# A change to a kernel

A Trainium2 kernel in Tile. Each change is traced through the code before it is run; then its result is given, and at the end why.

## The inputs

From the reference program:

~~~python
D_MODEL = 1024
BATCH = 1
SEQ = 2048
DEPTH = 1
CHUNK = 64
N_MIXERS = 2
CONV_WIDTH = 3
N_HEADS = 16
HEAD_DIM = D_MODEL // N_HEADS
LEFT_CHUNKS = 8
BAND = (LEFT_CHUNKS + 1) * CHUNK
MAX_REL_DIST = 256
N_REL = 2 * MAX_REL_DIST + 1
D_FF = (((8 * D_MODEL + 2) // 3 + 255) // 256) * 256
N_CONV_LAYERS = (DEPTH + N_MIXERS - 1) // N_MIXERS
N_ATTN_LAYERS = DEPTH // N_MIXERS
N_ADA = 6
RMS_EPS = 1e-6
NEG_INF = -1e30
kernel_name = "hybrid_conv_chunkattn_sandwich_adaln"
_drawn_inputs = setup_inputs
def setup_inputs(seed: int = 0) -> dict:
    key = jax.random.key(seed)
    ks = jax.random.split(key, 14)
    f32 = jnp.float32
    sd = D_MODEL ** -0.5
    x = jax.random.normal(ks[0], (BATCH, SEQ, D_MODEL), f32)
    c = jax.random.normal(ks[1], (BATCH, D_MODEL), f32)
    ada_w = jax.random.normal(ks[2], (DEPTH, D_MODEL, N_ADA * D_MODEL), f32) * (0.5 * sd)
    ada_b = jax.random.normal(ks[3], (DEPTH, N_ADA * D_MODEL), f32) * 0.02
    norm_gains = 1.0 + 0.02 * jax.random.normal(ks[4], (DEPTH, 4, D_MODEL), f32)
    conv_w_in = jax.random.normal(ks[5], (N_CONV_LAYERS, D_MODEL, 3 * D_MODEL), f32) * sd
    conv_w = jax.random.normal(ks[6], (N_CONV_LAYERS, CONV_WIDTH, D_MODEL), f32) * (CONV_WIDTH ** -0.5)
    conv_w_out = jax.random.normal(ks[7], (N_CONV_LAYERS, D_MODEL, D_MODEL), f32) * sd
    attn_w_qkv = jax.random.normal(ks[8], (N_ATTN_LAYERS, D_MODEL, 3 * D_MODEL), f32) * sd
    attn_rel_bias = jax.random.normal(ks[9], (N_ATTN_LAYERS, N_HEADS, N_REL), f32) * 0.1
    attn_w_out = jax.random.normal(ks[10], (N_ATTN_LAYERS, D_MODEL, D_MODEL), f32) * sd
    ffn_w_gate_up = jax.random.normal(ks[11], (DEPTH, D_MODEL, 2 * D_FF), f32) * sd
    ffn_w_down = jax.random.normal(ks[12], (DEPTH, D_FF, D_MODEL), f32) * (D_FF ** -0.5)
    return {"x": x, "c": c, "ada_w": ada_w, "ada_b": ada_b, "norm_gains": norm_gains,
            "conv_w_in": conv_w_in, "conv_w": conv_w, "conv_w_out": conv_w_out,
            "attn_w_qkv": attn_w_qkv, "attn_rel_bias": attn_rel_bias, "attn_w_out": attn_w_out,
            "ffn_w_gate_up": ffn_w_gate_up, "ffn_w_down": ffn_w_down}
def setup_inputs(seed=0):
    import zlib
    import numpy as np
    out = dict(_drawn_inputs(seed))
    spreads = {}
    factors = {'norm_gains': 3.769}
    for name, (base, spread) in spreads.items():
        noise = np.random.default_rng([zlib.crc32(name.encode()), seed]).standard_normal(out[name].shape)
        drawn = base * np.exp(spread * noise) if base else spread * noise
        out[name] = __import__('jax').numpy.asarray(drawn.astype(out[name].dtype))
    for name, factor in factors.items():
        out[name] = (out[name] * factor).astype(out[name].dtype)
    return out
~~~

## The kernel

This version passes the check below. Parts that the changes do not touch are left out, as marked.

~~~python
from contextlib import ExitStack
from functools import partial
import numpy as np
import concourse.bass as bass
import concourse.tile as tile
from concourse import mybir
from concourse._compat import with_exitstack
F32 = mybir.dt.float32
F32R = mybir.dt.float32r
AF = mybir.ActivationFunctionType
ALU = mybir.AluOpType
P = 128
D = 1024
T = 2048
FF = 2816
KD = D // P
NF = FF // P
FH = NF // 2
EPS = 1e-6
CH = 512
NU = 2
SUBS = ((0, 4), (4, 4), (8, 3))
LEAD = 3
WHOLE, BLOCKS, SUMS, HIGH, LOW = 5, 9, 7, 5, 4
NBIG, NWP, NRAW, NTMP, NRB = 16, 7, 13, 9, 2
VB, VG, VW, VC = 0, 48, 80, 104
FEATURES = {"P1": "A11", "P2": "A12", "P3": "S4", "P4": "A22", "P5": "S1", "P6": "S2", "P7": "S3"}
LEAD_TURN = ("P1", "P2", "P7", "P6", "P5", "P3", "P4")
OPEN_TURN = ("P1", "P7", "P2", "P6", "P5", "P3", "P4")
STEP_TURN = ("P1", "P2", "P6", "P5", "P3", "P7", "P4")
# ... lines 31 to 46 left out
):
    nc = tc.nc
    class Engine:
        def __init__(self, engine):
            self.engine = engine
        def __getattr__(self, op):
            f = getattr(self.engine, op)
            def emit(*args, **kwargs):
                return tc.keep_in_program_order(f(*args, **kwargs))
            return emit
    V, A, PE, G, SP = map(Engine, (nc.vector, nc.scalar, nc.tensor, nc.gpsimd, nc.sync))
    const = ctx.enter_context(tc.tile_pool(name="const", bufs=1))
    bigs, pairs, raws, sb = (ctx.enter_context(tc.tile_pool(name=n, bufs=1)) for n in ("bigs", "pairs", "raws", "sb"))
    dram = ctx.enter_context(tc.tile_pool(name="dram", bufs=1, space=bass.MemoryType.DRAM))
    ps = ctx.enter_context(tc.tile_pool(name="ps", bufs=1, space=bass.MemoryType.PSUM))
    def big(name, dt=F32):
        return bigs.tile([P, 4, CH], dt, tag="big", bufs=NBIG, name=name)
    def raw(name):
        return raws.tile([P, CH], F32, tag="raw", bufs=NRAW, name=name)
    def pair(name):
        return pairs.tile([P, 2, CH], F32, tag="wp", bufs=NWP, name=name)
    def tmp(name):
        return sb.tile([P, CH + 2], F32, tag="tmp", bufs=NTMP, name=name)
    def small(n, name):
        return sb.tile([P, n], F32, tag="small", bufs=16, name=name)
    def bank(name):
        return ps.tile([P, CH], F32, tag="mm", bufs=8, name=name)
    now = [0]
    waiting = []
    def later(slots, f):
        waiting.append((now[0] + slots, len(waiting), f))
    def run(gen):
        def step():
            n = next(gen, None)
            if n is not None:
                later(n, step)
        step()
    def due():
        while True:
            ready = [w for w in waiting if w[0] <= now[0]]
            if not ready:
                return
            for w in sorted(ready, key=lambda w: w[:2]):
                waiting.remove(w)
                w[2]()
    def spare_bank():
        s = slots[min(int(now[0]), len(slots) - 1)]
        return s.ph.kind in ("in", "gu") or s.op not in ("P1", "P2")
    vt = const.tile([P, 112 + 24], F32, name="vt")[:, :112]
    A.dma_start(vt, vec)
    ident = const.tile([P, P], F32, name="ident")
    c_half = [tmp(f"c1_{h}")[:, :CH] for h in range(2)]
    for h in range(2):
        A.dma_start(c_half[h], c_row[:, h * CH : (h + 1) * CH].to_broadcast((P, CH)))
    A.dma_start(ident, eye)
    one = const.tile([P, P], F32, name="one")
    V.memset(one, 1.0)
    mean = const.tile([P, 1], F32, name="mean")
    V.memset(mean, 1.0 / D)
    mhalf = const.tile([P, 4], F32, name="mhalf")
    V.memset(mhalf, -0.5)
    carry = const.tile([P, KD, 2], F32, name="carry")
    V.memset(carry, 0.0)
    cact = const.tile([P, KD], F32, name="cact")
    A.activation(cact, vt[:, VC : VC + KD], AF.Silu)
    V.tensor_scalar(vt[:, VG : VG + 4 * KD], vt[:, VG : VG + 4 * KD], -0.5, None, ALU.mult)
    mA = [const.tile([P, KD], F32, name=f"mA{i}") for i in range(2)]
    mB = [const.tile([P, KD], F32, name=f"mB{i}") for i in range(2)]
    mG = [const.tile([P, KD], F32, name=f"mG{i}") for i in range(2)]
    def col(t, k):
        return t[:, k : k + 1]
    def columns(row, r, n=4):
        A.copy(r[0:1, : n * P], row[0:1, : n * P])
        for c in range(n):
            PE.transpose(row[:, c : c + 1], r[0:1, c * P : (c + 1) * P], ident[0:1, 0:1])
    def mods_later(ms, pace):
        s2 = {(m, h): sb.tile([P, KD], F32, tag="ms", bufs=4, name=f"ms{m}_{h}") for m in ms for h in range(2)}
        for h in range(2):
# ... lines 125 to 129 left out
            def load(i, half=half, todo=todo, tiles=tiles):
                if i < len(todo):
                    m, n = todo[i]
                    tiles[i] = raw(f"ada{m}_{half.start}_{n}")
                    SP.dma_start(tiles[i], ada[m - 1, n][:, half])
# ... lines 135 to 137 left out
            yield pace
            A.activation(row, row, AF.Silu)
            load(2)
            yield pace
# ... lines 142 to 161 left out
    def root(v, name):
        p, t = small(4, name + "p"), small(4, name + "t")
        G.tensor_tensor(p, v, mhalf, ALU.pow)
        yield 1
        q = sb.tile([P, 4], F32, tag="q", bufs=8, name=name + "q")
        V.tensor_tensor(t, p, p, ALU.mult)
        V.tensor_tensor(t, t, v, ALU.mult)
        V.scalar_tensor_tensor(q, t, -3.0, p, ALU.add, ALU.mult)
        return q
    def at_once(gen):
        while True:
            try:
                next(gen)
            except StopIteration as e:
                return e.value
    def diagonal(q, name):
        dg = tmp(name + "d")
        for t in range(4):
            V.tensor_scalar(dg[:, t * P : (t + 1) * P], ident, q[:, t : t + 1], None, ALU.mult)
        return dg
    def spread(dg, name):
        ps_ = bank(name + "b")
        PE.matmul(ps_, one, dg[:, :CH], start=True, stop=True)
        rb = sb.tile([P, CH], F32, tag="rb", bufs=NRB, name=name + "r")
        A.copy(rb, ps_)
        return rb
    def spread_later(q, name, put, lag=4):
        dg = diagonal(q, name)
        yield lag
        put(spread(dg, name))
    def norm_of_sums(acc, name):
        st = bank(name + "s")
        for t in range(4):
            PE.matmul(st[:, t : t + 1], acc[:, t * P : (t + 1) * P], mean, start=True, stop=True)
        v = small(4, name + "v")
        V.tensor_scalar(v, st[:, :4], EPS, None, ALU.add)
        yield 1
        return (yield from root(v, name))
    def norm_of_rows(g, name, put):
        s = [small(4, f"{name}a{i}") for i in range(2)]
        for t in range(4):
            for i in range(2):
                xr = raw(f"xr{g}{t}{i}")
                r0 = g * CH + t * P
                SP.dma_start(xr, x[r0 : r0 + P, i * CH : (i + 1) * CH])
                yield 2
                A.activation(xr, xr, AF.Square, scale=1.0 / 32.0, accum_out=s[i][:, t : t + 1])
        yield 1
        v = small(4, name + "v")
        V.tensor_tensor(v, s[0], s[1], ALU.add)
        V.tensor_scalar(v, v, EPS, None, ALU.add)
        yield 1
        q = yield from root(v, name)
        yield 1
        yield from spread_later(q, name, put)
    def scratch(shape, name):
        return dram.tile(shape, F32, name=name)
    ops = ("A11", "A12", "A22", "S1", "S2", "S3", "S4")
    y_d = [{o: scratch([P, 4, CH], f"y{u}{o}") for o in ops} for u in range(NU)]
    act_d = [{o: scratch([P, FH, CH], f"act{u}{o}") for o in ops} for u in range(NU)]
    z_d = [[scratch([P, KD, CH], f"z{u}{c}") for c in range(2)] for u in range(NU)]
    x1_d = [[scratch([P, KD, CH], f"x1{u}{c}") for c in range(2)] for u in range(NU)]
    z2_d = [[scratch([P, KD, CH], f"z2{u}{c}") for c in range(2)] for u in range(NU)]
    weights = {"in": w_in, "out": w_out, "gu": w_gu, "down": w_down}
    kept = {}
    def width(kind, grp):
        return P * (SUBS[grp // 4][1] if kind == "down" else 4)
    def load_block(kind, grp, b):
        n = width(kind, grp)
        t = raw(f"{kind}{grp}b{b}")
        SP.dma_start(t[:, :n], weights[kind][grp, b][:, :n])
        return t[:, :n]
    class Blocks:
        NEEDS = {"P1": ("11",), "P2": ("21",), "P7": ("12", "22"), "P6": ("12", "22", "11+")}
        AFTER = {"P5": ("P2", "P6")}
        FROM = {"11": 0, "12": 1, "22": 2, "21": 3, "11+": 0}
        def __init__(self, kind, grp, opening=False):
            self.kind, self.grp, self.b, self.split, self.summed = kind, grp, {}, {}, set()
            self.opening = opening
        def load(self, op):
            for i in self.NEEDS.get(op, ()):
                if i not in self.b:
                    self.b[i] = load_block(self.kind, self.grp, self.FROM[i])
        def sum(self, op):
            b = self.b
            if op in ("P7", "P6") and "T3" not in self.summed:
                self.summed.add("T3")
                E = V if self.kind == "in" and self.opening else G
                E.tensor_tensor(b["12"], b["22"], b["12"], ALU.subtract)
            if op == "P6":
                G.tensor_tensor(b["11+"], b["12"], b["11+"], ALU.add)
            if op == "P5":
                G.tensor_tensor(b["21"], b["21"], b["11+"], ALU.subtract)
                G.tensor_tensor(b["11+"], b["22"], b["11+"], ALU.subtract)
        def operand(self, op):
            return self.b[{"P1": "11", "P2": "21", "P3": "22", "P4": "21", "P5": "11+", "P6": "11+", "P7": "12"}[op]]
    class Between(Blocks):
        TURN = ("P1", "P3", "P5", "P2", "P7", "P6", "P4")
        NEEDS = {"P1": ("11",), "P3": ("22",), "P5": ("12",), "P2": ("21",)}
        AFTER = {"P5": ("P1",), "P6": ("P5",), "P4": ("P2",)}
        def sum(self, op):
            b = self.b
            if op == "P5":
                V.tensor_tensor(b["11"], b["12"], b["11"], ALU.subtract)
            elif op == "P7":
                V.tensor_tensor(b["12"], b["22"], b["12"], ALU.subtract)
            elif op == "P6":
                V.tensor_tensor(b["11"], b["22"], b["11"], ALU.subtract)
            elif op == "P4":
                V.tensor_tensor(b["21"], b["21"], b["11"], ALU.subtract)
        def operand(self, op):
            return self.b[{"P1": "11", "P3": "22", "P5": "11", "P2": "21", "P7": "12", "P6": "11", "P4": "21"}[op]]
    class Single:
        AFTER = {}
        def __init__(self, kind, grp, cols):
            self.kind, self.grp, self.cols = kind, grp, cols
        def load(self, op):
            self.t = raw(f"{self.kind}{self.grp}{op}")[:, : self.cols.stop - self.cols.start]
            if op in ("P1", "P2", "P3"):
                src = weights[self.kind][self.grp, {"P1": 0, "P2": 3, "P3": 2}[op]]
            else:
                src = kept[self.kind, self.grp, op]
            SP.dma_start(self.t, src[:, self.cols])
        def sum(self, op):
            pass
        def operand(self, op):
            return self.t
    def sums_later(kind, grps, pace):
        for grp in grps:
            n = width(kind, grp)
            def done(op, t, grp=grp, n=n):
                kept[kind, grp, op] = scratch([P, CH], f"k{kind}{grp}{op}")
                later(3, lambda: A.dma_start(kept[kind, grp, op][:, :n], t))
            b11, b12 = (load_block(kind, grp, b) for b in (0, 1))
            yield pace
            b22 = load_block(kind, grp, 2)
            yield pace
            G.tensor_tensor(b11, b12, b11, ALU.subtract)
            done("P5", b11)
            b21 = load_block(kind, grp, 3)
            yield pace
            G.tensor_tensor(b12, b22, b12, ALU.subtract)
            done("P7", b12)
            yield pace
            G.tensor_tensor(b22, b22, b11, ALU.subtract)
            done("P6", b22)
            yield pace
            G.tensor_tensor(b21, b21, b22, ALU.subtract)
            done("P4", b21)
            yield pace
    class Weight:
        def __init__(self, kind, grp, op, of, keep=False, ks=None):
            self.kind, self.grp, self.op, self.of, self.keep = kind, grp, op, of, keep
            self.key = (kind, grp, op)
            self.n = width(kind, grp)
            if ks:
                self.n = len(ks) * P
                self.of = Single(kind, grp, slice(ks[0] * P, (ks[-1] + 1) * P))
            elif of:
                of.split[op] = self
        def whole(self):
            if self.of is None:
                self.w = pair(f"{self.kind}{self.grp}{self.op}k")
                SP.dma_start(self.w[:, :, : self.n], kept[self.key][:, :, : self.n])
        def blocks(self):
            if self.of:
                self.of.load(self.op)
        def sums(self):
            if self.of:
                for op in self.of.AFTER.get(self.op, ()):
                    advance("low", self.of.split[op].place)
                self.of.sum(self.op)
        def high(self):
            if self.of:
                self.t = self.of.operand(self.op)
                self.w = pair(f"{self.kind}{self.grp}{self.op}")
                A.copy(self.w[:, 0, : self.n].bitcast(F32R), self.t)
        def low(self):
            if self.of:
                w, n = self.w, self.n
                V.tensor_tensor(w[:, 1, :n].bitcast(F32R), self.t, w[:, 0, :n], ALU.subtract)
                if self.keep:
                    kept[self.key] = scratch([P, 2, CH], f"k{self.kind}{self.grp}{self.op}")
                    later(2, lambda: A.dma_start(kept[self.key][:, :, :n], w[:, :, :n]))
    class Phase:
        def __init__(self, kind, u):
            self.kind, self.u, self.name = kind, u, f"{kind}{u}"
            self.A = {}
            if kind == "in":
                self.groups = [(f, j) for j in ((0, 1, 2, 3), (1, 2, 0, 3))[u] for f in ("c", "C", "b")]
            elif kind == "gu":
                self.groups = [("g", f + FH * i) for f in range(FH) for i in range(2)]
            else:
                self.groups = [("z", i) for i in range(4)]
            self.state = [Group(self, n, *g) for n, g in enumerate(self.groups)]
    class Slot:
        def __init__(self, ph, n, op, sub=0):
# ... lines 359 to 361 left out
            if ph.kind == "down":
                self.key, self.ks, subs = sub, range(SUBS[sub][1]), len(SUBS)
            elif ph.kind == "out" and op in ("P1", "P2"):
                self.ks, subs = (range(3), range(3, 4))[sub], 2
            self.first, self.last = sub == 0, sub == subs - 1
# ... lines 367 to 370 left out
    def resident(ph):
        turn = OPEN_TURN if ph.name == "in0" else LEAD_TURN
        s = [Slot(ph, n, op) for op in turn for n in range(LEAD)]
        for n in range(LEAD, len(ph.groups)):
            s += [Slot(ph, n, "P1"), Slot(ph, n, "P2")]
            if n > LEAD:
                s.append(Slot(ph, n - 1, "P3"))
            s += [Slot(ph, n, "P6"), Slot(ph, n, "P7")]
            if n > LEAD:
                s.append(Slot(ph, n - 1, "P4"))
            s.append(Slot(ph, n, "P5"))
        return s + [Slot(ph, n, "P3"), Slot(ph, n, "P4")]
    def lockstep(ph):
        if ph.kind == "down":
            turn = [("P1", 0), ("P1", 1), ("P2", 0), ("P2", 1), ("P1", 2), ("P2", 2)]
            turn += [(op, s) for op in STEP_TURN[2:] for s in range(len(SUBS))]
        else:
            turn = [("P1", 0), ("P2", 0), ("P1", 1), ("P2", 1)] + [(op, 0) for op in STEP_TURN[2:]]
        s = [Slot(ph, n, op, sub) for op, sub in turn for n in range(4)]
        if ph.last:
            s[-12:] = sorted(s[-12:], key=lambda x: (x.n, x.sub))
        return s
    class Group:
        def __init__(self, ph, n, what, i):
            self.ph, self.n, self.what, self.i = ph, n, what, i
            self.name = f"{ph.name}{what}{i}"
            self.done = set()
        def dst(self, c):
            if self.what == "z":
                tok, n = {"11": (0, self.i), "21": (1, self.i), "22": (1, self.i + 4)}[c]
                return self.ph.z(tok, n)
            if self.what == "g" and c != "22" and self.n != LEAD - 1:
                return self.act(c == "21")
            t = tmp(f"{self.name}_{c}")
            setattr(self, "t" + c, t)
            return t[:, 2:]
        def act(self, tok):
            k, pos = self.i % FH, 2 * (self.i // FH)
            if k not in self.ph.y:
                self.ph.y[k] = big(f"{self.ph.name}a{k}")
            return self.ph.y[k][:, pos + tok, :]
        def after(self, op):
            if op == "P1":
                self.c11 = self.dst("11")
                A.copy(self.c11, self.pa)
            elif op == "P2":
                V.tensor_tensor(self.c11, self.pb, self.c11, ALU.add)
                self.ready("11")
            elif op == "P6":
                self.c21 = self.dst("21")
                A.copy(self.c21, self.pa)
            elif op == "P5":
                self.c22 = self.dst("22")
                A.copy(self.c22, self.pa)
            elif op == "P4":
                V.tensor_tensor(self.c21, self.pd, self.c21, ALU.add)
                self.ready("21")
            elif op == "P3":
                self.ready("12")
            self.done.add(op)
            if op in ("P5", "P7") and {"P5", "P7"} <= self.done:
                V.tensor_tensor(self.c22, self.pd, self.c22, ALU.add)
                self.ready("22")
        def ready(self, c):
            self.done.add(c)
            getattr(self, "ready_" + self.what)(c)
        def ready_c(self, c, lower=0):
            ph, j = self.ph, self.i + lower
            if c == "12":
                t = self.t11
                V.tensor_tensor(t[:, 2:], self.pa, t[:, 2:], ALU.mult)
                V.tensor_copy(t[:, 0:2], carry[:, j, :])
                self.taps(t, j, 2 * (lower // 4))
            if {"21", "22"} <= self.done and c in ("21", "22"):
                t = self.t21
                V.tensor_tensor(t[:, 2:], t[:, 2:], self.t22[:, 2:], ALU.mult)
                V.tensor_copy(t[:, 0:2], self.t11[:, CH : CH + 2])
                V.tensor_copy(carry[:, j, :], t[:, CH : CH + 2])
                self.taps(t, j, 2 * (lower // 4) + 1)
        def ready_C(self, c):
            self.ready_c(c, 4)
        def taps(self, u, j, pos):
            ph = self.ph
            if self.i not in ph.y:
                ph.y[self.i] = big(f"{ph.name}y{self.i}")
            t = ph.y[self.i][:, pos, :]
            w = lambda tap: col(vt, VW + tap * KD + j)
            def rest():
                V.scalar_tensor_tensor(t, u[:, 1 : CH + 1], w(1), t, ALU.mult, ALU.add)
                V.scalar_tensor_tensor(t, u[:, 0:CH], w(0), t, ALU.mult, ALU.add)
            lag = 0.5 if self.n < LEAD else 1.5
            later(lag, lambda: A.activation(t, u[:, 2:], AF.Copy, scale=w(2)))
            later(lag + (0.5 if self.n < LEAD else 1), rest)
        def ready_b(self, c):
# ... lines 465 to 478 left out
        def ready_g(self, c):
            if c in ("11", "21"):
                t = self.c11 if c == "11" else self.c21
                later(2 if c == "11" else 1.5, lambda: A.activation(t, t, AF.Silu))
            elif c == "12":
                V.tensor_tensor(self.act(0), self.pa, self.c11, ALU.mult)
            if c == "21":
                later(2.5, self.last_g)
        def last_g(self):
            ph, k = self.ph, self.i % FH
            V.tensor_tensor(self.act(1), self.c21, self.c22, ALU.mult)
            if self.i >= FH:
                later(1, partial(store_operands, act_d[ph.u], k, ("A11", ph.y[k][:, 0, :]), ("A12", ph.y[k][:, 2, :])))
                run(sums(ph.y[k], act_d[ph.u], k, f"{self.name}s"))
# ... lines 493 to 511 left out
    def add_square(acc, key, z, name, E=G, lag=1):
        if key not in acc:
            acc[key] = tmp(name)
            A.activation(acc[key][:, :CH], z, AF.Square)
        else:
            sq = tmp(name)
            A.activation(sq[:, :CH], z, AF.Square)
            later(lag, lambda: E.tensor_tensor(acc[key][:, :CH], acc[key][:, :CH], sq[:, :CH], ALU.add))
    def store_operands(d, k, *os):
        for o, src in os:
            SP.dma_start(d[o][:, k, :], src)
    def sums(t, d, k, name):
        s1, s2, s4 = (tmp(f"{name}{i}")[:, :CH] for i in (1, 2, 4))
        store = partial(store_operands, d, k)
# ... lines 526 to 538 left out
        store(("S4", s4))
    def high(t, kn, name):
        hi = big(name + "h", F32R)
        A.copy(hi[:, :kn, :], t[:, :kn, :])
        return hi
    def low(t, hi, kn, name=None):
        lo = big(name + "l", F32R) if name else t.bitcast(F32R)
        V.tensor_tensor(lo[:, :kn, :], t[:, :kn, :], hi[:, :kn, :].bitcast(F32), ALU.subtract)
        return hi, lo
    def scaled(t, i, kk, rb, k4):
        V.scalar_tensor_tensor(t[:, k4, :], t[:, k4, :], col(mA[i], kk * 4 + k4), rb, ALU.mult, ALU.mult)
    def shifted(t, i, kk, k4):
        A.activation(t[:, k4, :], t[:, k4, :], AF.Identity, bias=col(mB[i], kk * 4 + k4))
    class Features:
        def __init__(self, ph, src, rb, i):
            self.ph, self.src, self.rb, self.i, self.t, self.hi = ph, src, rb, i, {}, {}
            self.place = {"a": (0, 0), "b": (0, 1), "c": (1, 0), "d": (1, 1)}
        def load(self, *keys):
            for key in keys:
                self.t[key] = big(f"{self.ph.name}{key}")
                self.src(self.t[key], *self.place[key])
        def scale(self, key, k4s=range(4)):
            tok, kk = self.place[key]
            for k4 in k4s:
                scaled(self.t[key], self.i, kk, self.rb[tok], k4)
        def shift(self, key, k4s=range(4)):
            for k4 in k4s:
                shifted(self.t[key], self.i, self.place[key][1], k4)
        def s3(self):
            t = self.t
            t["e"] = big(f"{self.ph.name}e")
            V.tensor_tensor(t["e"], t["a"], t["c"], ALU.subtract)
        def s1(self):
            V.tensor_tensor(self.t["c"], self.t["c"], self.t["d"], ALU.add)
        def s2(self):
            V.tensor_tensor(self.t["a"], self.t["c"], self.t["a"], ALU.subtract)
        def s4(self):
            V.tensor_tensor(self.t["b"], self.t["b"], self.t["a"], ALU.subtract)
        SOURCE = {"A11": "a", "A12": "b", "S3": "e", "S2": "a", "S1": "c", "S4": "b", "A22": "d"}
        def high(self, op):
            self.hi[op] = high(self.t[self.SOURCE[op]], 4, self.ph.name + op)
        def low(self, op):
            self.ph.A[op, 0] = low(self.t[self.SOURCE[op]], self.hi[op], 4, self.ph.name + op)
    def normalized(f, at, early):
# ... lines 583 to 596 left out
    def loaded(ph, slots, first):
        d = (y_d if ph.kind == "out" else act_d)[ph.u]
        tiles = {}
        for n, s in enumerate(slots):
            if s.n == 0:
# ... lines 602 to 607 left out
                def load(op=op, k0=k0, k=k, t=tiles[op, s.key], name=name):
                    if not t:
                        t[0] = big(name)
                    SP.dma_start(t[0][:, k, :], d[op][:, k0 + k.start : k0 + k.stop, :])
                def upper(k=k, t=tiles[op, s.key], name=name):
                    if len(t) < 2:
                        t[1] = big(name + "h", F32R)
                    A.copy(t[1][:, k, :], t[0][:, k, :])
                def lower(op=op, key=s.key, k=k, t=tiles[op, s.key]):
                    lo = t[0].bitcast(F32R)
                    V.tensor_tensor(lo[:, k, :], t[0][:, k, :], t[1][:, k, :].bitcast(F32), ALU.subtract)
                    ph.A[op, key] = t[1], lo
# ... lines 620 to 625 left out
    slots, first, own = [], {}, {}
    for ph in phases:
        ph.last = ph is phases[-1]
        own[ph.name] = s = resident(ph) if ph.kind in ("in", "gu") else lockstep(ph)
        ph.y, ph.parts, ph.acc, ph.tiles_done = {}, {}, {}, [0, 0]
        if slots and slots[-1].ph.kind in ("in", "gu"):
            first[ph.name] = len(slots) - 2
            slots[-2:] = s[:2] + slots[-2:] + s[2:]
# ... lines 634 to 637 left out
    def schedule(slot, f):
        events.setdefault(max(slot, 0), []).append(f)
    order, of = [], {}
    in_between = {"in0": [("gu", 0)], "in1": [("gu", g) for g in (1, 2)]}
    extra = {}
    for name, groups in in_between.items():
        extra[name] = [Weight(k, g, op, b, True) for k, g in groups for b in [Between(k, g)]
                       for op in Between.TURN]
    count = {}
    position = []
    for s in slots:
        ph = s.ph
        if ph.kind in ("out", "down"):
            w = Weight(ph.kind, s.grp, s.op, None, ks=s.ks)
        elif s.n < LEAD and ph.name != "in0" or ph.name == "in1" and s.g.i == 2:
            w = Weight(ph.kind, s.grp, s.op, None)
        else:
            b = of.setdefault((ph.name, s.n), Blocks(ph.kind, s.grp, ph.name == "in0" and s.n < LEAD))
            w = Weight(ph.kind, s.grp, s.op, b, ph.name == "in0" and s.g.i in (1, 2))
        s.w = w
        position.append(len(order))
        order.append(w)
        if s.n >= LEAD and extra.get(ph.name):
            n = count[ph.name] = count.get(ph.name, 0) + 1
            total = 7 * (len(ph.groups) - LEAD)
            every = 7 * len(in_between[ph.name])
            while extra[ph.name] and every - len(extra[ph.name]) < n * every / (total - 6):
                order.append(extra[ph.name].pop(0))
    position += [len(order) - 1] * 16
    for i, w in enumerate(order):
        w.place = i
    steps = {"whole": [0, WHOLE], "blocks": [0, BLOCKS], "low": [0, LOW], "high": [0, HIGH], "sums": [0, SUMS]}
    BEFORE = {"low": "high", "high": "sums", "sums": "blocks"}
    def advance(step, to):
        st = steps[step]
        while st[0] <= to:
            if step in BEFORE:
                advance(BEFORE[step], st[0])
            getattr(order[st[0]], step)()
            st[0] += 1
    def supply(i):
        for step, (_, ahead) in steps.items():
            advance(step, position[i + ahead])
    rb1 = {}
    def put(d, key, rb):
        d[key] = rb
    def after_out(ph, tok):
        u = ph.u
        rb = {}
        yield 7
        q = yield from norm_of_sums(ph.acc[tok], f"n{u}{tok}")
        yield (24 if u == 0 else 34) + 8 * tok
        yield from spread_later(q, f"n{u}{tok}", partial(put, rb, 0))
        acc = {}
        tiles = {}
        def load(k):
            z, xt = raw(f"zz{u}{tok}{k}"), raw(f"xx{u}{tok}{k}")
            SP.dma_start(z, z_d[u][tok][:, k, :])
            SP.dma_start(xt, xt_d[u * 2 + tok, k // 4][:, (k % 4) * CH : (k % 4 + 1) * CH])
            tiles[k] = z, xt
# ... lines 698 to 701 left out
        for k in range(KD):
            if k + 2 < KD:
                load(k + 2)
            z, xt = tiles.pop(k)
            V.scalar_tensor_tensor(z, z, col(mG[0], k), rb[0], ALU.mult, ALU.mult)
            V.tensor_tensor(xt, xt, z, ALU.add)
            later(2, partial(add_square, acc, 0, xt, f"nq{u}{tok}{k}"))
            later(3, partial(A.dma_start, x1_d[u][tok][:, k, :], xt))
            yield 2
        yield 7
        rb1[u, tok] = yield from norm_of_sums(acc[0], f"m{u}{tok}")
    def after_down(ph, tok):
        u = ph.u
        rb = {}
        if ph.last and tok:
            yield 1
            yield from last_half(ph)
# ... lines 719 to 721 left out
        if not ph.last:
            yield 22 + 10 * tok
        yield from spread_later(q, f"o{u}{tok}", partial(put, rb, 0), 2 if ph.last else 4)
        tiles = {}
        def load(k):
            xt = raw(f"xo{u}{tok}{k}")
            SP.dma_start(xt, x1_d[u][tok][:, k, :])
            if ph.last:
                z = ph.z(tok, k)
            else:
                z = raw(f"zo{u}{tok}{k}")
                SP.dma_start(z, z2_d[u][tok][:, k, :])
            tiles[k] = z, xt
# ... lines 735 to 738 left out
        for k in range(KD):
            if k + 2 < KD:
                load(k + 2)
            z, xt = tiles.pop(k)
            V.scalar_tensor_tensor(z, z, col(mG[1], k), rb[0], ALU.mult, ALU.mult)
            V.tensor_tensor(xt, xt, z, ALU.add)
            later(1, partial(A.dma_start, out_tile(u, tok, k), xt))
            yield 1.5 if ph.last else 2
    def out_tile(u, tok, k):
        return out[u * 2 + tok, k // 4][:, (k % 4) * CH : (k % 4 + 1) * CH]
    ON_PE = (4, 5, 6, 7, 0)
    def last_half(ph):
        u, tok = ph.u, 1
        sums = {}
        def add_x(k):
            sums[k] = bank(f"lastx{k}")
            PE.matmul(sums[k], ident, ph.xt[k], start=True, stop=False, skip_group_check=True)
        st = bank("lasts")
        for k in ON_PE[:2]:
            add_x(k)
        for i, sq in enumerate((ph.acc[tok], ph.sq)):
            for t in range(4):
                PE.matmul(col(st, 4 * i + t), sq[:, t * P : (t + 1) * P], mean, start=True, stop=True)
        for k in ON_PE[2:]:
            add_x(k)
        v = small(4, "lastv")
        V.tensor_scalar(v, st[:, :4], EPS, None, ALU.add)
        V.tensor_tensor(v, v, st[:, 4:8], ALU.add)
        dg = diagonal(at_once(root(v, "last")), "last")
        b = bank("lastb")
        PE.matmul(b, one, dg[:, :CH], start=True, stop=True)
        for k in ON_PE + tuple(k for k in range(KD) if k not in ON_PE):
            z, xt = ph.z(tok, k), ph.xt[k]
            V.tensor_tensor(z, z, b, ALU.mult)
            if k in ON_PE:
                PE.matmul(sums[k], ident, z, start=False, stop=True, skip_group_check=True)
                A.copy(xt, sums[k])
                A.dma_start(out_tile(u, tok, k), xt)
            else:
# ... lines 778 to 780 left out
    def before_last(ph):
        ph.xt = {}
        for k in range(KD):
            ph.xt[k] = raw(f"xl{k}")
            SP.dma_start(ph.xt[k], x1_d[ph.u][1][:, k, :])
    for ph in phases:
        if ph.kind not in ("out", "down"):
            continue
        ph.zt = {}
        def z(tok, n, ph=ph):
            if (tok, n // 4) not in ph.zt:
                ph.zt[tok, n // 4] = big(f"{ph.name}z{tok}{n // 4}")
            return ph.zt[tok, n // 4][:, n % 4, :]
        def tile_ready(tok, n, zt, ph=ph):
            if not ph.last:
                d = (z_d if ph.kind == "out" else z2_d)[ph.u][tok]
                later(1, partial(SP.dma_start, d[:, n, :], zt))
        def half_ready(tok, ph=ph):
            run((after_out if ph.kind == "out" else after_down)(ph, tok))
        ph.z, ph.tile_ready, ph.half_ready = z, tile_ready, half_ready
    def from_xt(u):
        return lambda t, tok, kk: SP.dma_start(t, xt_d[u * 2 + tok, kk].rearrange("p (a b) -> p a b", a=4))
    def start():
        ph = phases[0]
        rb, mods, rows, xr = {}, {}, {}, {}
        f = Features(ph, from_xt(0), rb, 0)
        s2 = [sb.tile([P, KD], F32, tag="ms", bufs=4, name=f"ms1_{h}") for h in range(2)]
        two = lambda ap: ap.rearrange("p (a b) -> p a b", a=2)
        pair_of = lambda t, i: t[:, 2 * i : 2 * i + 2, :]
        def load_rows(tok):
            xr[tok] = [big(f"xr{tok}_{i}") for i in range(2)]
            for r in range(4):
                r0 = tok * CH + r * P
                SP.dma_start(pair_of(xr[tok][r // 2], r % 2), two(x[r0 : r0 + P, :]))
        def load_scale(q):
            t = mods[1, q] = big(f"ada1_{q}")
            for i in range(2):
                SP.dma_start(pair_of(t, i), two(ada[0, 2 * q + i]))
        def load_shift(q):
            t = mods[0, q] = big(f"ada0_{q}")
            for i in range(2):
                SP.dma_start(pair_of(t, i), two(ada1[2 * q + i]))
        sq = {}
        def squares(tok, rs):
            if tok not in sq:
                sq[tok] = small(4, f"a{tok}")
            for r in rs:
                t = pair_of(xr[tok][r // 2], r % 2)
                A.activation(t, t, AF.Square, scale=1.0 / 32.0, accum_out=col(sq[tok], r))
        def factor(tok):
            v = small(4, f"v{tok}")
            V.tensor_scalar(v, sq[tok], EPS, None, ALU.add)
            return diagonal(at_once(root(v, f"r{tok}")), f"r{tok}")
        def shifts(q):
            t = mods[0, q].rearrange("p a b -> p (a b)").rearrange("p (k n) -> p k n", k=KD)
            rows[q] = bank(f"pms{q}")
            for k in range(KD):
                PE.matmul(rows[q][0:1, :256], col(cact, k), t[:, k, :], start=k == 0, stop=k == KD - 1)
        def turned(q):
            columns(rows[q], mods[0, q][:, 0, :], 2)
        def scales(q, i):
            for h in range(2):
                t = mods[1, q][:, 2 * i + h, :]
                V.tensor_tensor_reduce(t, t, c_half[h], 1.0, 0.0, ALU.mult, ALU.add, col(s2[h], 2 * q + i))
        def fold(q):
            n = slice(2 * q, 2 * q + 2)
            t = small(2, f"mf{q}")
            V.tensor_tensor(t, s2[0][:, n], s2[1][:, n], ALU.add)
            V.tensor_tensor(t, t, vt[:, VB + KD + n.start : VB + KD + n.stop], ALU.add)
            V.scalar_tensor_tensor(mA[0][:, n], t, 1.0, vt[:, VG + n.start : VG + n.stop], ALU.add, ALU.mult)
            V.tensor_tensor(mB[0][:, n], rows[q][:, :2], vt[:, VB + n.start : VB + n.stop], ALU.add)
        def mult(key, k4):
            t = f.t[key][:, k4, :]
            V.tensor_tensor(t, t, rb[f.place[key][0]], ALU.mult)
        def shift(key, k4):
            t, k = f.t[key][:, k4, :], f.place[key][1] * 4 + k4
            A.activation(t, t, AF.Identity, bias=col(mB[0], k), scale=col(mA[0], k))
        def upper(op, k4):
            if (op, 0) not in ph.A:
                ph.A[op, 0] = big(f"{ph.name}{op}h", F32R), big(f"{ph.name}{op}l", F32R)
            A.copy(ph.A[op, 0][0][:, k4, :], f.t[f.SOURCE[op]][:, k4, :])
        def lower(op, k4):
            hi, lo = ph.A[op, 0]
            V.tensor_tensor(lo[:, k4, :], f.t[f.SOURCE[op]][:, k4, :], hi[:, k4, :].bitcast(F32), ALU.subtract)
        def products(first, ks, ns=range(3)):
            for k in ks:
                for n in ns:
                    multiply(slots[first + n], (k,), follow=False)
        def follow(first, ns=range(3)):
            for n in ns:
                slots[first + n].g.after(slots[first + n].op)
        for h in range(2):
            A.activation(c_half[h], c_half[h], AF.Silu)
        load_rows(0)
        load_scale(0)
        load_shift(0)
        f.load("a")
        advance("blocks", 2)
        load_scale(1)
        load_shift(1)
        load_rows(1)
        f.load("c")
        advance("blocks", 5)
        load_shift(2)
        load_scale(2)
        load_shift(3)
        f.load("b")
        advance("blocks", 8)
        load_scale(3)
        f.load("d")
        squares(0, range(4))
        dg = factor(0)
        rb[0] = spread(dg, "r0")
        scales(0, 0)
        scales(0, 1)
        shifts(0)
        for k in range(4):
            mult("a", k)
        advance("high", 2)
        turned(0)
        advance("low", 2)
        scales(1, 0)
        fold(0)
        shifts(1)
        for k in range(2):
            shift("a", k)
            upper("A11", k)
            lower("A11", k)
        scales(1, 1)
        squares(1, range(2))
        turned(1)
        fold(1)
        squares(1, range(2, 4))
        products(0, range(2))
        dg = factor(1)
        for k in range(2, 4):
            shift("a", k)
            upper("A11", k)
            lower("A11", k)
        products(0, range(2, 4))
        advance("sums", 5)
        advance("high", 4)
        rb[1] = spread(dg, "r1")
        f.t["e"] = big(f"{ph.name}e")
        shifts(2)
        def e(k):
            V.tensor_tensor(f.t["e"][:, k, :], f.t["a"][:, k, :], f.t["c"][:, k, :], ALU.subtract)
            upper("S3", k)
        for k in range(4):
            mult("c", k)
            shift("c", k)
            if k:
                e(k - 1)
                advance("low", 2 + k)
            if k > 1:
                lower("S3", k - 2)
        e(3)
        lower("S3", 2)
        lower("S3", 3)
        products(3, range(2))
        shifts(3)
        products(3, range(2, 3))
        turned(2)
        products(3, range(3, 4))
        follow(0)
        scales(2, 0)
        scales(2, 1)
        advance("sums", 11)
        advance("high", 8)
        advance("low", 8)
        fold(2)
        for k in range(4):
            mult("b", k)
        for k in range(2):
            shift("b", k)
            upper("A12", k)
            lower("A12", k)
        turned(3)
        scales(3, 0)
        scales(3, 1)
        fold(3)
        for k in range(2, 4):
            shift("b", k)
            upper("A12", k)
            lower("A12", k)
        follow(3)
        products(6, range(4), range(2))
        for k in range(4):
            mult("d", k)
            shift("d", k)
            if k < 3:
                advance("high", 9 + k)
        for k in range(4):
            V.tensor_tensor(f.t["a"][:, k, :], f.t["d"][:, k, :], f.t["e"][:, k, :], ALU.subtract)
            upper("S2", k)
        follow(6, range(2))
        products(6, range(4), range(2, 3))
        for k in range(4):
            if k < 3:
                advance("low", 9 + k)
            lower("S2", k)
        follow(6, range(2, 3))
        for i, step in ((9, f.s1), (9, partial(f.high, "S1")), (10, partial(f.low, "S1")), (11, f.s4),
                        (12, partial(f.high, "S4")), (13, partial(f.low, "S4")),
                        (14, partial(f.high, "A22")), (15, partial(f.low, "A22"))):
            schedule(i, step)
    for ph in phases[1:]:
        f = first[ph.name]
        if ph.kind in ("out", "down"):
            loaded(ph, own[ph.name], f)
            continue
        turn = {}
        for i, s in enumerate(slots):
            if s.ph is ph and s.n == 0 and s.op not in turn:
                turn[s.op] = i
        def at(op, off, fn, turn=turn):
            schedule(turn[op] + off, fn)
        if ph.kind == "in":
            rb_in = {}
            for tok in range(2):
                g = ph.u * 2 + tok
                schedule(f - 66 + 26 * tok, lambda g=g, tok=tok: run(norm_of_rows(g, f"r{g}", partial(put, rb_in, tok))))
            normalized(Features(ph, from_xt(ph.u), rb_in, 0), at, 0)
        else:
            rb = {}
            src = lambda t, tok, kk, u=ph.u: SP.dma_start(t, x1_d[u][tok][:, kk * 4 : kk * 4 + 4, :])
            for tok, op in ((0, "P1"), (1, "P7")):
                go = lambda u=ph.u, tok=tok, rb=rb: run(spread_later(rb1[u, tok], f"h{u}{tok}", partial(put, rb, tok)))
                at(op, -14 - 2 * ph.u, go)
            normalized(Features(ph, src, rb, 1), at, 2 * ph.u)
    schedule(24, lambda: run(sums_later("out", range(4), 2)))
    schedule(first["gu0"] + 64, lambda: run(sums_later("down", range(12), 1.1)))
    schedule(first["out0"] + 8, lambda: run(mods_later((2, 3), 1.25)))
    schedule(first["in1"] + 60, lambda: run(mods_later((4,), 1.25)))
    schedule(first["down0"] + 22, lambda: run(mods_later((5,), 2)))
    schedule(first["down1"] + 73, lambda: before_last(phases[-1]))
    def multiply(s, ks=None, follow=True):
        g, op = s.g, s.op
        ks = ks or s.ks
        if s.first and op in ("P1", "P2", "P7") and ks[0] == 0:
            t = bank(f"{s.ph.name}{op}_{s.n}")
            setattr(g, {"P1": "pa", "P2": "pb", "P7": "pd"}[op], t)
        acc = {"P2": "pb", "P7": "pd", "P4": "pd"}.get(op, "pa")
        acc = getattr(g, acc)
        hi, lo = s.ph.A[FEATURES[op], s.key]
        begin = s.first and op in ("P1", "P2", "P7")
        last = s.last and ks[-1] == s.ks[-1]
        for k in ks:
            c = slice((k - s.ks[0]) * P, (k - s.ks[0] + 1) * P)
            wh, wl = s.w.w[:, 0, c].bitcast(F32R), s.w.w[:, 1, c].bitcast(F32R)
            PE.matmul(acc, wh, hi[:, k, :], start=begin and k == 0, stop=False, skip_group_check=True)
            PE.matmul(acc, wl, hi[:, k, :], start=False, stop=False, skip_group_check=True)
            PE.matmul(acc, wh, lo[:, k, :], start=False, stop=last and k == ks[-1], skip_group_check=True)
        if last and follow:
            g.after(op)
    start()
# ... lines 1037 to 1050 left out
def kernel(x, c, ada_w, ada_b, norm_gains, conv_w_in, conv_w, conv_w_out,
# ... lines 1052 to 1056 left out
    def blocks(w, pairs, subs):
        w = asn(w)
        half = w.shape[0] // 2
        r = np.zeros((len(subs) * len(pairs), 4, P, CH), np.float32)
        for s, (k0, kn) in enumerate(subs):
            for n, (c1, c2) in enumerate(pairs):
                for b, (h, c) in enumerate(((0, c1), (0, c2), (1, c2), (1, c1))):
                    t = w[h * half + k0 * P : h * half + (k0 + kn) * P, c * P : (c + 1) * P]
                    r[s * len(pairs) + n, b, :, : kn * P] = t.reshape(kn, P, P).transpose(1, 0, 2).reshape(P, kn * P)
        return r
# ... lines 1067 to 1085 left out
    args = [nc.dram_tensor(n, a.shape, F32, kind="ExternalInput").ap() for n, a in arrays.items()]
    args.append(nc.dram_tensor("out_d", (T // CH, 2, P, 4 * CH), F32, kind="ExternalOutput").ap())
    with tile.TileContext(nc) as tc:
        hybrid_conv_layer(tc, *args)
    r = run_bass_kernel_spmd(nc, [arrays], core_ids=[0])
# ... lines 1091 to 1093 left out
~~~

## The check

Each version is built for the chip and then run in the instruction-level simulator with its race detector on. The run must end, and the outputs must be finite and agree with the reference within bounds. A version can fail by a data race, a semaphore race, a deadlock, NaN or inf, wrong values, a read of memory that it has not written, or a refusal by the build. The simulator fills memory that was never written with NaN and refuses most reads of bytes that still belong to an earlier tile. Tile gives a tile its slot at its first write; tiles of one tag take their slots in the order in which the code first writes them, while other ready work may be reordered; a deadlock over slots is found when the kernel is built. The race detector takes semaphore waits and drains, with what follows from them, as order. Queue order serves between TensorE's matmuls and transposes, except in the row-tile case below; on another engine it does not order a compute instruction's write after an earlier compute instruction's read, whatever the distance. It also counts as data races, when nothing orders them, two engines on one PSUM bank and 32-partition quadrant, reads included; two matmuls from different row tiles of one tiling mode into one bank and quadrant; and two Pool instructions in which different Q7 cores both read or both write the same 16 partitions, the cores being counted from each operand's start partition. A wait on an engine's compute instruction covers its earlier compute instructions. Most reads of SBUF or PSUM bytes last written under another tensor's name are refused, padding included.

## Change 1, to the kernel above

~~~diff
--- before.py
+++ after.py
@@ -243,16 +243,15 @@
                 if i not in self.b:
                     self.b[i] = load_block(self.kind, self.grp, self.FROM[i])
         def sum(self, op):
-            b = self.b
+            b, E = self.b, V if self.opening else G
             if op in ("P7", "P6") and "T3" not in self.summed:
                 self.summed.add("T3")
-                E = V if self.kind == "in" and self.opening else G
                 E.tensor_tensor(b["12"], b["22"], b["12"], ALU.subtract)
             if op == "P6":
-                G.tensor_tensor(b["11+"], b["12"], b["11+"], ALU.add)
+                E.tensor_tensor(b["11+"], b["12"], b["11+"], ALU.add)
             if op == "P5":
-                G.tensor_tensor(b["21"], b["21"], b["11+"], ALU.subtract)
-                G.tensor_tensor(b["11+"], b["22"], b["11+"], ALU.subtract)
+                E.tensor_tensor(b["21"], b["21"], b["11+"], ALU.subtract)
+                E.tensor_tensor(b["11+"], b["22"], b["11+"], ALU.subtract)
         def operand(self, op):
             return self.b[{"P1": "11", "P2": "21", "P3": "22", "P4": "21", "P5": "11+", "P6": "11+", "P7": "12"}[op]]
     class Between(Blocks):
@@ -827,10 +826,13 @@
             for r in rs:
                 t = pair_of(xr[tok][r // 2], r % 2)
                 A.activation(t, t, AF.Square, scale=1.0 / 32.0, accum_out=col(sq[tok], r))
-        def factor(tok):
+        def factor(tok, meanwhile=lambda: None):
             v = small(4, f"v{tok}")
             V.tensor_scalar(v, sq[tok], EPS, None, ALU.add)
-            return diagonal(at_once(root(v, f"r{tok}")), f"r{tok}")
+            steps = root(v, f"r{tok}")
+            next(steps)
+            meanwhile()
+            return diagonal(at_once(steps), f"r{tok}")
         def shifts(q):
             t = mods[0, q].rearrange("p a b -> p (a b)").rearrange("p (k n) -> p k n", k=KD)
             rows[q] = bank(f"pms{q}")
@@ -869,16 +871,14 @@
         def follow(first, ns=range(3)):
             for n in ns:
                 slots[first + n].g.after(slots[first + n].op)
-        for h in range(2):
-            A.activation(c_half[h], c_half[h], AF.Silu)
         load_rows(0)
         load_scale(0)
         load_shift(0)
         f.load("a")
         advance("blocks", 2)
+        load_rows(1)
         load_scale(1)
         load_shift(1)
-        load_rows(1)
         f.load("c")
         advance("blocks", 5)
         load_shift(2)
@@ -889,40 +889,44 @@
         load_scale(3)
         f.load("d")
         squares(0, range(4))
+        for h in range(2):
+            A.activation(c_half[h], c_half[h], AF.Silu)
         dg = factor(0)
         rb[0] = spread(dg, "r0")
         scales(0, 0)
         scales(0, 1)
         shifts(0)
+        advance("high", 2)
         for k in range(4):
             mult("a", k)
-        advance("high", 2)
+        advance("low", 2)
+        squares(1, range(1))
         turned(0)
-        advance("low", 2)
-        scales(1, 0)
         fold(0)
-        shifts(1)
+        squares(1, range(1, 2))
         for k in range(2):
             shift("a", k)
             upper("A11", k)
             lower("A11", k)
-        scales(1, 1)
-        squares(1, range(2))
-        turned(1)
-        fold(1)
         squares(1, range(2, 4))
         products(0, range(2))
-        dg = factor(1)
+        scales(1, 0)
+        dg = factor(1, partial(scales, 1, 1))
+        shifts(1)
+        ps_ = bank("r1b")
+        PE.matmul(ps_, one, dg[:, :CH], start=True, stop=True)
+        turned(1)
+        rb[1] = sb.tile([P, CH], F32, tag="rb", bufs=NRB, name="r1r")
+        A.copy(rb[1], ps_)
+        fold(1)
         for k in range(2, 4):
             shift("a", k)
             upper("A11", k)
             lower("A11", k)
         products(0, range(2, 4))
         advance("sums", 5)
-        advance("high", 4)
-        rb[1] = spread(dg, "r1")
+        advance("high", 5)
         f.t["e"] = big(f"{ph.name}e")
-        shifts(2)
         def e(k):
             V.tensor_tensor(f.t["e"][:, k, :], f.t["a"][:, k, :], f.t["c"][:, k, :], ALU.subtract)
             upper("S3", k)
@@ -930,22 +934,21 @@
             mult("c", k)
             shift("c", k)
             if k:
+                advance("low", 2 + k)
                 e(k - 1)
-                advance("low", 2 + k)
             if k > 1:
                 lower("S3", k - 2)
         e(3)
         lower("S3", 2)
         lower("S3", 3)
         products(3, range(2))
+        shifts(2)
+        products(3, range(2, 4))
+        turned(2)
         shifts(3)
-        products(3, range(2, 3))
-        turned(2)
-        products(3, range(3, 4))
         follow(0)
         scales(2, 0)
         scales(2, 1)
-        advance("sums", 11)
         advance("high", 8)
         advance("low", 8)
         fold(2)
@@ -955,30 +958,31 @@
             shift("b", k)
             upper("A12", k)
             lower("A12", k)
-        turned(3)
+        products(6, range(2), range(2))
         scales(3, 0)
         scales(3, 1)
+        turned(3)
         fold(3)
         for k in range(2, 4):
             shift("b", k)
             upper("A12", k)
             lower("A12", k)
         follow(3)
-        products(6, range(4), range(2))
+        products(6, range(2, 4), range(2))
+        advance("sums", 11)
         for k in range(4):
             mult("d", k)
             shift("d", k)
-            if k < 3:
-                advance("high", 9 + k)
+        follow(6, range(2))
+        products(6, range(4), range(2, 3))
+        advance("high", 11)
         for k in range(4):
             V.tensor_tensor(f.t["a"][:, k, :], f.t["d"][:, k, :], f.t["e"][:, k, :], ALU.subtract)
             upper("S2", k)
-        follow(6, range(2))
-        products(6, range(4), range(2, 3))
-        for k in range(4):
-            if k < 3:
-                advance("low", 9 + k)
-            lower("S2", k)
+            if k:
+                advance("low", 8 + k)
+                lower("S2", k - 1)
+        lower("S2", 3)
         follow(6, range(2, 3))
         for i, step in ((9, f.s1), (9, partial(f.high, "S1")), (10, partial(f.low, "S1")), (11, f.s4),
                         (12, partial(f.high, "S4")), (13, partial(f.low, "S4")),
~~~

### Trace

1. The hunks in order.
- `Blocks.sum`: `E = V if self.opening else G` now covers the T3, P6 and P5 sums. It touches the raw block tiles of the first three groups of `in0`.
- `factor` takes `meanwhile` and runs it between the Pool `pow` and the vector steps of `root`.
- The Silu on `c_half` moves from before the loads to after `squares(0, range(4))`.
- `load_rows(1)` moves ahead of `load_scale(1)`. This touches the `big` tag, 16 slots.
- In the opening, `high`/`low` advances, `squares(1, ...)`, `scales(1, ...)`, `shifts(1)`, `turned(1)` and `fold(1)` move. `spread(dg, "r1")` becomes an open-coded bank `r1b` and an `rb` tile, with `turned(1)` between them. This touches the `mm` tag, 8 banks, and the `rb` tag, 2 slots.
- `shifts(2)`, `turned(2)` and `shifts(3)` move after or between the `products(3, ...)` calls. `advance("sums", 11)` moves later.
- `products(6, range(2), range(2))` now stands before `turned(3)` and `fold(3)`. The later parts become `products(6, range(2, 4), range(2))`, and the `follow(6)`, `high`, `low` and S2 steps are reordered.

2. Blocks on VectorE. Could the engine choice break an operand rule? All three operands are raw SBUF tiles `[P, CH]` starting at partition 0, F32, so `tensor_tensor` on VectorE takes them. For P5 the order remains: `b["21"]` minus the old `11+`, then `11+` rewritten. `sums` for P5 first calls `advance("low", self.of.split[op].place)` for P2 and P6, which emits the readers of `21` and `11+` first. Tile orders the reads and writes across engines. Closed.

3. `factor`. `root` is a generator that runs `G.tensor_tensor(p, v, mhalf, ALU.pow)` up to `yield 1`. `next(steps)` runs that far, `meanwhile()` emits `scales(1, 1)`, and `at_once(steps)` resumes and returns `q`. `scales(1, 1)` reads `mods[1, 1]` and `c_half` and writes column 3 of `s2[h]`; `fold(1)` reads columns 2 and 3, and both `scales(1, 0)` and `scales(1, 1)` precede it. Closed.

4. `c_half`. First reader: `scales(0, 0)`. The Silu calls now stand before `factor(0)`, which precedes `scales(0, 0)`. The bytes come from the two `A.dma_start` broadcasts. Closed.

5. The `big` tag. First writes: xr0 ×2, ada1_0, ada0_0, a, xr1 ×2, ada1_1, ada0_1, c, ada0_2, ada1_2, ada0_3, b, ada1_3, d: 16. Next come A11h and A11l. Before them xr0 ×2 are done with (`squares(0)`), ada1_0 too (`scales(0, ...)`), and ada0_0 (`turned(0)`). `e` and the S3 pair come after `squares(1, ...)` and `turned(1)`. By then 8 tiles have been freed against 5 taken. The A12 pair makes 7. No shortage up to there.

6. The `rb` tag: `r0r`, then `r1r`, two slots for two tiles. `r1r` is written by `A.copy(rb[1], ps_)` ahead of the `mult("c", k)` reads. Closed.

7. The `mm` tag: each tile is `[P, CH]` F32, one bank, `bufs=8`. Which products write which bank? `OPEN_TURN` begins P1, P7, P2, so slots 0 to 2 give `pa`, 3 to 5 give `pd`, 6 to 8 give `pb`. Order of first writes in the new code: r0b, pms0, pa0, pa1, pa2, pms1, r1b, pd0, pd1, pd2, pms2, pms3, pb0, pb1, then pb2.

8. Lifetimes. r0b ends at `A.copy(rb, ps_)`; pms*q* ends at `fold(q)`, which reads `rows[q][:, :2]` after the transposes of `columns`. r1b ends at its copy. `pa` serves P1 and later P6, P5 and P3 through `.get(op, "pa")`. `pd` serves P7 and later P4. `follow(0)` and `follow(3)` therefore release neither: P1's `after` only copies `pa`, and P7's adds nothing until P5 is done. `pb` ends at P2's `after`.

9. First trips: r0b, pms0, pa0..2, pms1, r1b make 7 and fit. pd0 is the eighth. pd1 and pd2 need two releases: r0b (copied early) and pms0 (`fold(0)`) are both earlier in program order. pms2 takes the bank of pms1, released by `fold(1)`, and pms3 takes that of r1b. Occupancy after `shifts(3)`: pa 3, pd 3, pms2, pms3: 8. Fits exactly.

10. Next. `fold(2)` releases pms2, so 7 are held: pa0..2, pd0..2, pms3. Then `products(6, range(2), range(2))` runs `for k in ks: for n in ns`. At k=0, n=0, `multiply` makes `bank("in0P2_0")`, the eighth. At k=0, n=1 it makes `in0P2_1`, a ninth.

11. Can anything release a bank before that matmul? Candidates: pms3, whose last accesses are in `turned(3)` and `fold(3)`. Both now stand after `products(6, range(2), range(2))`. `turned(3)` contains `PE.transpose(row[:, c : c + 1], ...)` on TensorE, and every instruction passes through `tc.keep_in_program_order(...)`, so it cannot overtake the waiting matmul. pb0 is released only by `follow(6, range(2))`, later still. pa and pd need the P6/P4 matmuls, also later on TensorE. So pb1 waits for a release that waits behind pb1 on the same queue.

12. Does the count agree with the passing code? There `turned(3)`, `fold(3)` and `follow(3)` come before `products(6, range(4), range(2))`, so pa 3, pd 3, pb0, pb1 make exactly 8, and `pb2` comes after `follow(6, range(2))`. The constant 8 is thus tight, and the move adds the one bank of pms3. If the turn were `LEAD_TURN` instead, the same count holds with pb and pd exchanged at that point, since `follow(3)` also stands later.

13. Could two tiles share a bank? The Trainium skill's PSUM page gives 8 banks of 2 KiB per partition, and one `[P, CH]` F32 tile is 512 × 4 = 2048 bytes, a whole bank, so no spare room exists.

14. Remaining places, briefly. In the S2 loop, `advance("low", 8 + k)` runs for k=1..3, to 9, 10, 11, after `advance("high", 11)`, so the highs exist. `lower("S2", k - 1)` follows `upper("S2", k - 1)`, and `lower("S2", 3)` closes it. The postponed `advance("sums", 11)` changes little, because `advance("high", 8)` pulls sums up to 8 through `BEFORE`.

15. Weighing: the ninth bank is demanded on every schedule, because the slot order follows the code's first writes and TensorE's order is pinned. No earlier fault was found. The forecast is a slot deadlock on the `mm` tag, found while the kernel is built, at the first write of `in0P2_1`.

Verdict before the run: it deadlocks (chance of passing: 4 in 100).

### Result

The version deadlocked.

~~~text
DeadlockException: Deadlock detected!
Tile gu0b0_687 (needed by I-688, InstDMACopy from kernel.py::55) is waiting for a slot of tag 'raw' of pool 'raws' (bufs=13); all of that tag's slots are held by in0b0_541, in0b1_176, in0b2_178, in0b3_199, in1b0_544, in1b1_180, in1b2_182, in1b3_201, in2b0_547, in2b1_184, in2b2_186, in2b3_203, in3b0_665.
Tile in0P2_1_501 (needed by I-502, InstMatmult from kernel.py::55) is waiting for a slot of tag 'mm' of pool 'ps' (bufs=8); all of that tag's slots are held by in0P1_0_282, in0P1_1_286, in0P1_2_290, in0P2_0_497, in0P7_0_401, in0P7_1_405, in0P7_2_409, pms3_452.
If the tiles on a line above must be live at the same time, raise bufs= for their tag or give some of them another tag.
  line 1092, in kernel: with tile.TileContext(nc) as tc:
~~~

## Trying a fix

Steps 10 and 11 found it: `in0P2_1_501` is the ninth `mm` tile, and `pms3_452` is freed only by the later `turned(3)` and `fold(3)`. The raw line follows: `fold(3)` also holds back VectorE's `advance("sums", 11)`, so `in0b1_176` stays held against `gu0b0_687`.

~~~diff
--- before.py
+++ after.py
@@ -959,9 +959,10 @@
             upper("A12", k)
             lower("A12", k)
-        products(6, range(2), range(2))
+        products(6, range(2), range(1))
         scales(3, 0)
         scales(3, 1)
         turned(3)
         fold(3)
+        products(6, range(2), range(1, 2))
         for k in range(2, 4):
             shift("b", k)
~~~

The early product now takes only `in0P2_0`, the eighth bank, after `fold(2)`. `in0P2_1` follows `fold(3)`, which frees `pms3`; `in0P2_2` follows `follow(6, range(2))`. Each group keeps its order of k, and its bank its start flag. VectorE then reaches the P6 sums, which free three raw tiles for `gu0b0`. The count of eight stays tight, and a later fault in the reordered opening or in the VectorE sums could still be hidden, but none shows in a recount. Chance of passing: 86 in 100.

The patched version passed the check.

The run confirms that the repaired order builds and passes the check; it does not separate the order of the releases, and the patched version was not run on a chip. The patch cures the fault: group 0's products keep their early place, and `in0P2_1` opens after `fold(3)`. It gives up running group 1's first two k steps ahead of `turned(3)`. No other printed place needs the same change.

## Why change 1 failed

When all slots of a tag are taken, a further tile can take one only when an earlier holder's last use can come before that first write. With `bufs=8` and TensorE pinned by `keep_in_program_order`, a bank whose last uses follow a transpose written later cannot serve the waiting matmul. In the kernel before the change, `turned(3)` and `fold(3)` preceded `products(6, range(4), range(2))`, so the bank of `pms3` was free.

On a chip. The build stops while the instructions are being ordered, so no program exists and nothing reaches a chip.

The trace in hindsight. The forecast was right, and by the real cause: steps 10 and 11 decided it, with step 12 matching the count to the code before the change. The count in step 5 holds too. The message bears out what step 11 says of `pa` and `pd`: all six were still held. It adds a `raw` wait that the trace did not name, and that wait was gone too once the patched version had moved only the products of group 1. The wait came through the postponed `advance("sums", 11)`, which step 14 passed over as changing little: it looked at the sums up to 8 but not at the P6 sums, 9 to 11, which release the raw tiles and now stand behind `fold(3)` on VectorE.

To carry over. When matmuls that open new accumulation banks move ahead of the steps that finish another bank, count the live banks at each first write, and check whether the releasing instruction sits behind the waiting one on TensorE, or depends on one that does, as `fold(3)` depends on `turned(3)`.
